# Rescheduling the tail of the mLSTM mixer: gate filler spread, two-part last head norm, output projection interleaved with the last head's transposes

A Trainium2 kernel in raw Bass, reviewed for correctness before it was run.

## The reference

~~~python
import jax, jax.numpy as jnp
from jax import lax
import numpy as np
D_MODEL = 1024
BATCH = 1
SEQ = 512
DEPTH = 2
DEC_BATCH = 1
DEC_SEQ = 256
PAST_LEN = 128
N_MIXERS = 2
N_A = (DEPTH + 1) // 2
N_B = DEPTH // 2
CHUNK = 64
EPS = 1e-6
MLSTM_HEADS = 4
MLSTM_QK = D_MODEL // 2
MLSTM_V = D_MODEL
MLSTM_DK = MLSTM_QK // MLSTM_HEADS
MLSTM_DV = MLSTM_V // MLSTM_HEADS
MLSTM_IN = 2 * MLSTM_QK + 2 * MLSTM_V + 4 * MLSTM_HEADS
M_INIT = -1e30
GLA_HEADS = 4
GLA_K = D_MODEL // 2
GLA_V = D_MODEL
GLA_DK = GLA_K // GLA_HEADS
GLA_DV = GLA_V // GLA_HEADS
GLA_RANK = 16
GLA_TAU = 16.0
GLA_IN = 2 * GLA_K + 2 * GLA_V + 2 * GLA_RANK
D_FF = ((8 * D_MODEL // 3 + 255) // 256) * 256
kernel_name = "bidir_mlstm_gla_hybrid_encoder"
def _rmsnorm(x, g):
    xf = x.astype(jnp.float32)
    y = xf * lax.rsqrt(jnp.mean(xf * xf, axis=-1, keepdims=True) + EPS)
    return (y * g.astype(jnp.float32)).astype(x.dtype)
def _heads(a, n_heads):
    b, t, _ = a.shape
    return a.reshape(b, t, n_heads, -1).transpose(0, 2, 1, 3)
def _merge_heads(a):
    b, n, t, d = a.shape
    return a.transpose(0, 2, 1, 3).reshape(b, t, n * d)
def _to_chunks(a):
    b, h, t = a.shape[:3]
    a = a.reshape((b, h, t // CHUNK, CHUNK) + a.shape[3:])
    return jnp.moveaxis(a, 2, 0)
def _from_chunks(a):
    a = jnp.moveaxis(a, 0, 2)
    return a.reshape(a.shape[:2] + (a.shape[2] * a.shape[3],) + a.shape[4:])
def _flip(a):
    return jnp.flip(a, axis=2)
def _mlstm_scan(q, k, v, ig, lf):
    bsz, nh, _, dk = q.shape
    dv = v.shape[-1]
    causal = jnp.tril(jnp.ones((CHUNK, CHUNK), dtype=bool))
    def step(carry, inp):
        C, n, m = carry
        qc, kc, vc, ic, fc = inp
        b = jnp.cumsum(fc, axis=-1)
        dmat = jnp.where(causal, b[..., :, None] - b[..., None, :] + ic[..., None, :], -jnp.inf)
        m_inter = b + m[..., None]
        m_t = jnp.maximum(m_inter, jnp.max(dmat, axis=-1))
        w_inter = jnp.exp(m_inter - m_t)
        s = jnp.einsum('bhtd,bhjd->bhtj', qc, kc) * jnp.exp(dmat - m_t[..., None])
        num = (w_inter[..., None] * jnp.einsum('bhtd,bhdv->bhtv', qc, C)
               + jnp.einsum('bhtj,bhjv->bhtv', s, vc))
        den = w_inter * jnp.einsum('bhtd,bhd->bht', qc, n) + jnp.sum(s, axis=-1)
        hc = num / jnp.maximum(jnp.abs(den), jnp.exp(-m_t))[..., None]
        g_last = b[..., -1]
        wk_log = g_last[..., None] - b + ic
        m_new = jnp.maximum(g_last + m, jnp.max(wk_log, axis=-1))
        w_c = jnp.exp(g_last + m - m_new)
        kw = kc * jnp.exp(wk_log - m_new[..., None])[..., None]
        C = w_c[..., None, None] * C + jnp.einsum('bhjd,bhjv->bhdv', kw, vc)
        n = w_c[..., None] * n + jnp.sum(kw, axis=-2)
        return (C, n, m_new), hc
    init = (jnp.zeros((bsz, nh, dk, dv), jnp.float32),
            jnp.zeros((bsz, nh, dk), jnp.float32),
            jnp.full((bsz, nh), M_INIT, jnp.float32))
    _, hs = lax.scan(step, init, (_to_chunks(q), _to_chunks(k), _to_chunks(v),
                                  _to_chunks(ig), _to_chunks(lf)))
    return _from_chunks(hs)
def _gla_scan(q, k, v, lg):
    bsz, nh, _, dk = q.shape
    dv = v.shape[-1]
    causal = jnp.tril(jnp.ones((CHUNK, CHUNK), dtype=bool))
    def step(S, inp):
        qc, kc, vc, gc = inp
        bc = jnp.cumsum(gc, axis=-2)
        qe = qc * jnp.exp(bc)
        ke = kc * jnp.exp(-bc)
        a = jnp.where(causal, jnp.einsum('bhtd,bhjd->bhtj', qe, ke), 0.0)
        o = jnp.einsum('bhtd,bhdv->bhtv', qe, S) + jnp.einsum('bhtj,bhjv->bhtv', a, vc)
        b_last = bc[..., -1, :]
        kd = kc * jnp.exp(b_last[..., None, :] - bc)
        S = jnp.exp(b_last)[..., None] * S + jnp.einsum('bhjd,bhjv->bhdv', kd, vc)
        return S, o
    init = jnp.zeros((bsz, nh, dk, dv), jnp.float32)
    _, os_ = lax.scan(step, init, (_to_chunks(q), _to_chunks(k), _to_chunks(v), _to_chunks(lg)))
    return _from_chunks(os_)
def _mlstm_mixer(h, w_in, b_gate, head_g, w_out):
    bsz, t, _ = h.shape
    f32 = jnp.float32
    proj = h @ w_in
    q, k, v, o, gt = jnp.split(proj, [MLSTM_QK, 2 * MLSTM_QK, 2 * MLSTM_QK + MLSTM_V,
                                      2 * MLSTM_QK + 2 * MLSTM_V], axis=-1)
    q = _heads(q, MLSTM_HEADS).astype(f32) * (MLSTM_DK ** -0.5)
    k = _heads(k, MLSTM_HEADS).astype(f32)
    v = _heads(v, MLSTM_HEADS).astype(f32)
    gt = (gt + b_gate).astype(f32).reshape(bsz, t, 4, MLSTM_HEADS).transpose(2, 0, 3, 1)
    ig_f, fg_f, ig_b, fg_b = gt[0], gt[1], gt[2], gt[3]
    h_f = _mlstm_scan(q, k, v, ig_f, jax.nn.log_sigmoid(fg_f))
    h_b = _flip(_mlstm_scan(_flip(q), _flip(k), _flip(v), _flip(ig_b),
                            _flip(jax.nn.log_sigmoid(fg_b))))
    hs = _rmsnorm(h_f + h_b, head_g.reshape(MLSTM_HEADS, 1, MLSTM_DV))
    y = _merge_heads(hs) * jax.nn.sigmoid(o.astype(f32))
    return y.astype(h.dtype) @ w_out
def _gla_mixer(h, w_in, w_a2, b_a, head_g, w_out):
    f32 = jnp.float32
    proj = h @ w_in
    q, k, v, r, a_f, a_b = jnp.split(proj, [GLA_K, 2 * GLA_K, 2 * GLA_K + GLA_V,
                                            2 * GLA_K + 2 * GLA_V,
                                            2 * GLA_K + 2 * GLA_V + GLA_RANK], axis=-1)
    q = _heads(q, GLA_HEADS).astype(f32) * (GLA_DK ** -0.5)
    k = _heads(k, GLA_HEADS).astype(f32)
    v = _heads(v, GLA_HEADS).astype(f32)
    lg_f = jax.nn.log_sigmoid((a_f @ w_a2[0] + b_a[0]).astype(f32)) / GLA_TAU
    lg_b = jax.nn.log_sigmoid((a_b @ w_a2[1] + b_a[1]).astype(f32)) / GLA_TAU
    lg_f = _heads(lg_f, GLA_HEADS)
    lg_b = _heads(lg_b, GLA_HEADS)
    o_f = _gla_scan(q, k, v, lg_f)
    o_b = _flip(_gla_scan(_flip(q), _flip(k), _flip(v), _flip(lg_b)))
    os_ = _rmsnorm(o_f + o_b, head_g.reshape(GLA_HEADS, 1, GLA_DV))
    y = _merge_heads(os_) * jax.nn.silu(r.astype(f32))
    return y.astype(h.dtype) @ w_out
def _swiglu(h, w_gu, w_down):
    g, u = jnp.split(h @ w_gu, 2, axis=-1)
    return (jax.nn.silu(g) * u) @ w_down
def _trunk(x, norm_mix_g, norm_ffn_g, norm_final_g,
           mlstm_w_in, mlstm_b_gate, mlstm_head_g, mlstm_w_out,
           gla_w_in, gla_w_a2, gla_b_a, gla_head_g, gla_w_out,
           ffn_w_gu, ffn_w_down):
    for i in range(DEPTH):
        h = _rmsnorm(x, norm_mix_g[i])
        j = i // N_MIXERS
        if i % N_MIXERS == 0:
            x = x + _mlstm_mixer(h, mlstm_w_in[j], mlstm_b_gate[j], mlstm_head_g[j], mlstm_w_out[j])
        else:
            x = x + _gla_mixer(h, gla_w_in[j], gla_w_a2[j], gla_b_a[j], gla_head_g[j], gla_w_out[j])
        h = _rmsnorm(x, norm_ffn_g[i])
        x = x + _swiglu(h, ffn_w_gu[i], ffn_w_down[i])
    return _rmsnorm(x, norm_final_g)
def setup_inputs(seed: int = 0) -> dict:
    key = jax.random.key(seed)
    ks = jax.random.split(key, 20)
    f32 = jnp.float32
    nrm = lambda k, s, sc: jax.random.normal(k, s, f32) * sc
    gate_offset = jnp.repeat(jnp.array([0.0, 3.0, 0.0, 3.0], f32), MLSTM_HEADS)
    return {
        "x_prompt": nrm(ks[0], (BATCH, SEQ, D_MODEL), 1.0),
        "x_sample": nrm(ks[1], (DEC_BATCH, DEC_SEQ, D_MODEL), 1.0),
        "norm_mix_g": 1.0 + nrm(ks[2], (DEPTH, D_MODEL), 0.02),
        "norm_ffn_g": 1.0 + nrm(ks[3], (DEPTH, D_MODEL), 0.02),
        "norm_final_g": 1.0 + nrm(ks[4], (D_MODEL,), 0.02),
        "mlstm_w_in": nrm(ks[5], (N_A, D_MODEL, MLSTM_IN), D_MODEL ** -0.5),
        "mlstm_b_gate": gate_offset + nrm(ks[6], (N_A, 4 * MLSTM_HEADS), 0.1),
        "mlstm_head_g": 1.0 + nrm(ks[7], (N_A, MLSTM_V), 0.02),
        "mlstm_w_out": nrm(ks[8], (N_A, MLSTM_V, D_MODEL), MLSTM_V ** -0.5),
        "gla_w_in": nrm(ks[9], (N_B, D_MODEL, GLA_IN), D_MODEL ** -0.5),
        "gla_w_a2": nrm(ks[10], (N_B, 2, GLA_RANK, GLA_K), GLA_RANK ** -0.5),
        "gla_b_a": nrm(ks[11], (N_B, 2, GLA_K), 0.1),
        "gla_head_g": 1.0 + nrm(ks[12], (N_B, GLA_V), 0.02),
        "gla_w_out": nrm(ks[13], (N_B, GLA_V, D_MODEL), GLA_V ** -0.5),
        "ffn_w_gu": nrm(ks[14], (DEPTH, D_MODEL, 2 * D_FF), D_MODEL ** -0.5),
        "ffn_w_down": nrm(ks[15], (DEPTH, D_FF, D_MODEL), D_FF ** -0.5),
    }
def reference(x_prompt, x_sample, norm_mix_g, norm_ffn_g, norm_final_g,
              mlstm_w_in, mlstm_b_gate, mlstm_head_g, mlstm_w_out,
              gla_w_in, gla_w_a2, gla_b_a, gla_head_g, gla_w_out,
              ffn_w_gu, ffn_w_down):
    y_prompt = _trunk(x_prompt, norm_mix_g, norm_ffn_g, norm_final_g,
                      mlstm_w_in, mlstm_b_gate, mlstm_head_g, mlstm_w_out,
                      gla_w_in, gla_w_a2, gla_b_a, gla_head_g, gla_w_out,
                      ffn_w_gu, ffn_w_down)
    y_sample = _trunk(x_sample, norm_mix_g, norm_ffn_g, norm_final_g,
                      mlstm_w_in, mlstm_b_gate, mlstm_head_g, mlstm_w_out,
                      gla_w_in, gla_w_a2, gla_b_a, gla_head_g, gla_w_out,
                      ffn_w_gu, ffn_w_down)
    return (y_prompt, y_sample)
_drawn_inputs = setup_inputs
def setup_inputs(seed=0):
    import zlib
    import numpy as np
    out = dict(_drawn_inputs(seed))
    spreads = {}
    factors = {'norm_ffn_g': 2.774,
     'norm_final_g': 2.872,
     'mlstm_head_g': 3.997,
     'gla_b_a': 2.954,
     'gla_head_g': 6.312}
    for name, (base, spread) in spreads.items():
        noise = np.random.default_rng([zlib.crc32(name.encode()), seed]).standard_normal(out[name].shape)
        drawn = base * np.exp(spread * noise) if base else spread * noise
        out[name] = __import__('jax').numpy.asarray(drawn.astype(out[name].dtype))
    for name, factor in factors.items():
        out[name] = (out[name] * factor).astype(out[name].dtype)
    return out
~~~

## The kernel before

This version passed the check below.

Parts that the change does not touch are left out, as marked.

~~~python
from contextlib import ExitStack
import concourse.bass as bass
from concourse import mybir
F32 = mybir.dt.float32
F32R = mybir.dt.float32r
ALU = mybir.AluOpType
ACT = mybir.ActivationFunctionType
P = 128
SEQS = (512, 256)
T = sum(SEQS)
HT = T // 2
TT = T // P
D = 1024
KC = D // P
NH = 4
DK = 128
DV = 256
QK = NH * DK
DFF = 2816
W = 256
EPS = 1e-6
M_INIT = -1e30
GLA_TAU = 16.0
RANK = 16
PIVOT = P // 2 - 1
BLOCKS = (8, 8, 6)
PAIRS = 25
PQ, PK, PVAL, PO, POUT = 0, 1, 2, 4, 6
PGU, PDN = (8, 14, 20), (12, 18, 23)
FFP = sum(BLOCKS) // 2
X_BANK = [(1, 2, 3, 4, 5, 6, 7, 1), (5, 6, 7, 2, 3, 5, 6, 7)]
NORM_S = (0, 32, 48, 80)
Y_S = (16, 64)
FIRST_T = (0, 0, 0, 0, 4, 4)
LAST_T = (3, 3, 3, 3, 5, 5)
OUTS = [(0, 0), (0, 1), (0, 2), (0, 3), (1, 3), (1, 2), (1, 1), (1, 0), (0, 4), (0, 5), (1, 5), (1, 4)]
TURN_AT, SCORES_AT = (4, 6), 7
OUT_BANKS = [6 + i % 2 for i in range(12 * NH)]
GATE_BANK = 4
MAXIMA_AT = (1, 4, 8)
MAXIMA_BANKS = [(7, 6, 5)] + [(5, 5, 5)] * (NH - 1)
M_FILL = ((8, 8, 8, 0, 8, 8, 8, 0, 8, 8, 8, 24),) * 3 + ((12, 12, 12, 12, 0, 0, 0, 0, 0, 0, 0, 0),)
OUT_AT = (7, 8, 9, 10)
PIECES = [[(0, j) for j in range(4)], [(1, j) for j in range(4)], [(0, 4), (0, 5), (1, 4), (1, 5)]]
UPD = ((0, 1, 2, 4), (3, 2, 1, 5))
TURN = (7, 2, 3, 7)
KEY_BANK = (7, 3)
LOGIT_BANK = [((3, 7), (3, 7))] * 2 + [((0, 1), (2, 5))] * 2
def span(d, j):
    if d == 0:
        return j * P, (LAST_T[j] + 1 - j) * P
    return FIRST_T[j] * P, (j + 1 - FIRST_T[j]) * P
def offsets():
    out, at = {}, [0, 0]
    for d in range(2):
# ... lines 56 to 60 left out
OFF, PW = offsets()
def build(nc, x_prompt, x_sample, norm_mix_g, norm_ffn_g, norm_final_g,
# ... lines 63 to 69 left out
    with ExitStack() as ctx:
        def sb(name, shape, dt=F32, to=ctx):
            return to.enter_context(nc.sbuf_tensor(name, shape, dt))
        def sem(name):
            return ctx.enter_context(nc.semaphore(name))
# ... lines 75 to 93 left out
        x_keep = nc.dram_tensor("x_keep", [P, KC, T], F32).ap()
# ... lines 95 to 132 left out
        HV = 2 * T + TT * (DV + 1)
        HR = -(-HV // 4) * 4
# ... lines 135 to 156 left out
        bank = [ctx.enter_context(nc.psum_tensor(f"bank{i}", [P, 512], F32)) for i in range(8)]
# ... lines 158 to 209 left out
        def _(sp):
# ... lines 211 to 235 left out
            def keep_x(L):
                sp.wait_ge(ht_ready, NORM_S[2 * L] + 16)
                sp.dma_start(x_keep[:, :, :], xT[:, :, :]).then_inc(x_kept, 16)
            def bring_x(n):
# ... lines 240 to 247 left out
            for L in range(2):
# ... lines 249 to 256 left out
                for h in range(NH):
                    load_gate(L, h)
                sp.wait_ge(w_lo_ready, 2 * (q0 + POUT))
                load_out(L, 0, w_out[L][:, :, 0:W])
                sp.wait_ge(x_kept, 16 * (L + 1))
# ... lines 262 to 302 left out
        def _(pe):
            def mm(out, lhsT, rhs, start, stop):
                return nc.tensor.matmul(out, lhsT, rhs, start=start, stop=stop)
            def side_by_side(groups, parts, half, kdim, before=None, k_from=0, k_end=True):
                r_hi, r_lo = parts
                lasts = []
# ... lines 309 to 322 left out
            a_of = (lambda k: a_hi[:, k, :]), (lambda k: a_lo[:, k, :])
            def tile_begin(q, s):
                pe.wait_ge(w_lo_ready, 2 * q + s + 1)
                pe.wait_ge(taken[s], 4 * q)
            def of_tile(s, g):
                cs = slice(g % 2 * P, (g % 2 + 1) * P)
                return bank[4 * s + g][:, 0:HT], lambda k: w_hi[s][:, k, cs], lambda k: w_lo[s][:, k, cs]
            def tile_group(s, g, parts, kdim, before=None):
                last, = side_by_side([of_tile(s, g)], parts, g // 2, kdim, before)
                last.then_inc(mm_done[s], 1)
            def tile_seq(q, s, parts, kdim, before=(None,) * 4, hook=None):
                hook = hook or {}
                tile_begin(q, s)
# ... lines 336 to 352 left out
            def x_chunks(half):
                for t in range(3):
                    pe.wait_ge(x_loaded[3 * half + t], 16)
                for c in range(KC):
# ... lines 357 to 361 left out
                    if half:
                        pe.wait_ge(x_taken, max(8, j - 4))
                    for t in range(3):
                        last = nc.tensor.transpose(bank[X_BANK[half][c]][:, t * P:(t + 1) * P],
                                                   xs[:, 3 * half + t, c * P:(c + 1) * P], ident[:, :])
                    last.then_inc(x_t, 1)
                    if j == 3:
                        sum_squares(0, 0)
            x_chunks(0)
            x_chunks(1)
            def y_before(L, half):
                def before(k):
                    pe.wait_ge(lo_ready, Y_S[L] + 4 * (k // 2) + 2 * half + k % 2 + 1)
                return before
            def first_out(L, g, k0, k1):
                for last in side_by_side([of_tile(0, g)], y_of, g // 2, k1, y_before(L, g // 2), k0, k1 == KC):
                    last.then_inc(mm_done[0], 1)
            def gate_filler(q0):
                at = [0]
                def fill(n):
                    for _ in range(n):
                        unit, step = divmod(at[0], 3 * KC)
                        h, g = divmod(unit, 4)
                        k, part = divmod(step, 3)
                        if step == 0:
                            if g == 0:
                                pe.wait_ge(w_lo_ready, 2 * (q0 + PO) + h + 1)
                            if unit == 0:
                                pe.wait_ge(taken[1], 4 * (q0 + PO))
# ... lines 391 to 397 left out
                        if step == 3 * KC - 1:
                            last.then_inc(mm_done[h % 2], 1)
                        at[0] += 1
                return fill
            def mlstm(q0):
                fill = gate_filler(q0)
                def scores(h, tiles):
                    if h and tiles[0] == 0:
                        pe.wait_ge(p_ready, 12 * (h - 1) + 8)
                        if h >= 2:
                            pe.wait_ge(ht_ready, Y_S[0] + 4 * (h - 1))
                    if tiles[0] == 4:
                        pe.wait_ge(exp_done, 12 * (h + 1))
# ... lines 411 to 427 left out
                def output(h, i):
# ... lines 429 to 431 left out
                    if n >= 2:
                        pe.wait_ge(fin_done, n - 1)
                    else:
                        pe.wait_ge(exp_done, 8)
                    pe.wait_ge(p_ready, 12 * h + (t + 1 if i < 4 else 8 if i < 8 else 12))
                    js = range(FIRST_T[t], t + 1) if d == 0 else range(t, LAST_T[t] + 1)
                    for j in js:
                        at_c = OFF[d, j] + t * P - span(d, j)[0]
                        last = mm(bank[b][:, 0:DV + 1], decay[h % 2][:, d, at_c:at_c + P],
                                  v_all[:, h, j, :], j == js[0], j == js[-1])
                    last.then_inc(pv_ready, 1)
                def turn(h, g, b):
                    half, cc = g // 2, g % 2
                    pe.wait_ge(hsn_done, TT * (h + 1))
                    for t in range(3):
                        last = nc.tensor.transpose(bank[b][:, t * P:(t + 1) * P],
                                                   hs_m[h % 2][:, 3 * half + t, cc * P:(cc + 1) * P], ident[:, :])
                    last.then_inc(tr_ready, 1)
                pe.wait_ge(v_ones, 1)
                maxima(0, 0)
                pe.wait_ge(taken[0], 4 * (q0 + PO))
                scores(0, range(3))
                pe.wait_ge(taken[1], 4 * (q0 + PO))
                maxima(0, 1)
                maxima(0, 2)
                scores(0, (3,))
# ... lines 458 to 460 left out
                for h in range(NH):
                    for i in range(12):
# ... lines 463 to 465 left out
                        if h and i in TURN_AT:
                            pe.wait_ge(p_ready, 12 * h + 8)
                            for g in range(2):
                                turn(h - 1, 2 * TURN_AT.index(i) + g, 2 * TURN_AT.index(i) + g)
                        if h + 1 < NH and i == SCORES_AT:
                            scores(h + 1, range(4))
                        fill(M_FILL[h][i])
                        if h == NH - 1 and i in OUT_AT:
                            g = OUT_AT.index(i)
                            if g == 0:
                                tile_begin(q0 + POUT, 0)
                            pe.wait_ge(ht_ready, Y_S[0] + 4 * (h - 1) + g + 1)
                            first_out(0, g, 0, 4)
                    if h + 1 < NH:
                        scores(h + 1, (4, 5))
                pe.wait_ge(ht_ready, Y_S[0] + 4 * (NH - 1))
                pe.wait_ge(taken[1], 4 * (q0 + POUT))
                return lambda g: turn(NH - 1, g, 4 + g)
            def logit(h, d, half, b):
                mm(bank[b][:, 0:HT], w_a2[:, d, h * DK:(h + 1) * DK], rows_g[:, halves[half]], True, True
                   ).then_inc(z_ready, 1)
            def gla(q0):
                fill = gate_filler(q0)
                def gate_logits(h):
                    pe.wait_ge(state_step, 8 * (h - 1))
                    for half in range(2):
                        logit(h, 0, half, LOGIT_BANK[h][0][half])
                    pe.wait_ge(a_taken, 3 * (h - 1))
                    if h >= 3:
                        pe.wait_ge(ht_ready, Y_S[1] + 4 * (h - 3) + 2)
                    pe.wait_ge(hsn_done, TT * (NH + h - 2) + 2)
                    for half in range(2):
                        logit(h, 1, half, LOGIT_BANK[h][1][half])
                def chunk_scores(h, g):
                    if g < 2 and h >= 2:
                        pe.wait_ge(ht_ready, Y_S[1] + 4 * (h - 2) + 2 + g)
                    if g == 0 and h:
                        pe.wait_ge(a_taken, 3 * h)
                        pe.wait_ge(z_taken, 4 * min(h + 2, NH))
                    if g == 1 and h:
                        pe.wait_ge(kt_taken, 2 * h)
# ... lines 507 to 516 left out
                def keys_by_token(h, d):
                    if d == 0 and h:
                        pe.wait_ge(hsn_done, TT * (NH + h))
                    if d == 1:
                        pe.wait_ge(a_taken, 3 * h + 2)
# ... lines 522 to 525 left out
                def updates(h, d):
                    pe.wait_ge(kt_taken, 2 * h + d + 1)
                    if d == 0:
                        pe.wait_ge(z_taken, 4 * min(h + 2, NH))
                        if h:
                            pe.wait_ge(hsn_done, TT * (NH + h - 1) + 4)
                    if d == 1:
                        pe.wait_ge(z_taken, 4 * min(h + 2, NH))
                        pe.wait_ge(state_step, 8 * h)
                    for i, t in enumerate(UPD[d]):
# ... lines 536 to 539 left out
                def outputs(h, g):
# ... lines 541 to 544 left out
                    if g == 2 and h:
                        pe.wait_ge(ht_ready, Y_S[1] + 4 * h)
                    for i in range(2):
                        t = 2 * g + i
# ... lines 549 to 556 left out
                    last.then_inc(o_mm, 1)
                def turn(h, g, b):
                    half, cc = g // 2, g % 2
                    pe.wait_ge(hsn_done, TT * (NH + h) + 3 * (half + 1))
                    for t in range(3):
                        last = nc.tensor.transpose(bank[b][:, t * P:(t + 1) * P],
# ... lines 563 to 565 left out
                for h in range(NH):
# ... lines 567 to 591 left out
                    if h:
                        pe.wait_ge(kt_taken, 2 * h + 2)
                        turn(h - 1, 2, TURN[2])
                        pe.wait_ge(ht_ready, Y_S[1] + 4 * (h - 1) + 1)
                        turn(h - 1, 3, TURN[3])
                    fill(24)
# ... lines 598 to 600 left out
                    else:
                        fill(24)
                        outputs(h, 1)
                        outputs(h, 2)
                pe.wait_ge(taken[1], 4 * (q0 + POUT))
                pe.wait_ge(a_taken, 3 * NH)
                return lambda g: turn(NH - 1, g, 4 + g)
            for L in range(2):
# ... lines 609 to 611 left out
                def gates_and(half, gs=()):
# ... lines 613 to 621 left out
                    for last in lasts[1:]:
                        last.then_inc(mm_done[0], 1)
                tile_begin(q0, 0)
                if L == 0:
# ... lines 626 to 648 left out
                for i in range(2):
                    for s in range(2):
                        tile_begin(i + q0 + PVAL, s)
                        for t in range(TT):
# ... lines 653 to 658 left out
                            if t % 2 == 1:
                                last.then_inc(mm_done[s], 2 if t == TT - 1 else 1)
                        if L == 1 and i == 1:
                            for half in range(2):
# ... lines 663 to 666 left out
                        for t in range(TT):
                            last = nc.tensor.transpose(bank[3 + 4 * (t // 3)][:, (t % 3) * 100:(t % 3 + 1) * 100],
                                                       g_cols[0:100, t * P:(t + 1) * P], ident[0:100, 0:100])
                        last.then_inc(cols_t, 1)
                    if i == 0 and L == 1:
                        for half in range(2):
                            pe.wait_ge(z_taken, half + 1)
                            logit(0, 1, half, 3 + 4 * half)
                if L == 0:
                    pe.wait_ge(cols_ready, 2)
                last_turn = (mlstm if L == 0 else gla)(q0)
                q = q0 + POUT
                if L == 1:
                    tile_begin(q, 0)
                for k0, k1 in ((0 if L else 4, KC - 2), (KC - 2, KC)):
                    for g in range(4):
                        if k1 < KC and g >= 2:
                            last_turn(2 * g - 4)
                            last_turn(2 * g - 3)
                        first_out(L, g, k0, k1)
                pe.wait_ge(ht_ready, Y_S[L] + 4 * NH)
                tile_seq(q, 1, y_of, KC)
                def first_sum(q, e):
                    pe.wait_ge(taken[0], 4 * (q + 1))
                    sum_squares(e, 0)
                tile_seq(q + 1, 0, y_of, KC)
                tile_seq(q + 1, 1, y_of, KC, hook={2: lambda: first_sum(q + 1, e + 1)})
                for b, nb in enumerate(BLOCKS):
                    n_pairs = nb // 2
                    start = 0
                    if b == 0:
                        q = q0 + PGU[0]
                        for half in range(2):
                            for s in range(2):
# ... lines 701 to 703 left out
                                if s == 0:
                                    for last in side_by_side([of_tile(0, g) for g in gs], h_of, half, KC,
                                                             parts_of(e + 1, half)):
                                        last.then_inc(mm_done[0], 1)
                                else:
                                    tile_group(1, gs[0], h_of, KC)
# ... lines 710 to 760 left out
        def _(act):
            def split(q, s, wait=True):
                act.wait_ge(raw_loaded[s], 16 * (q + 1))
                if wait:
                    act.wait_ge(mm_done[s], 4 * q)
                nc.scalar.copy(w_hi[s][:, :, :], raw[s][:, :, :]).then_inc(w_hi_ready, 1)
            def split_gate(L, h):
                n = PAIRS * L + PO
                act.wait_ge(raw_loaded[h % 2], 16 * (n + h // 2 + 1))
                act.wait_ge(mm_done[(h + 1) % 2 if h else 0], 4 * (n + (h + 1) // 2))
                nc.scalar.copy(w_hi[0][:, :, :], raw[0][:, :, :]).then_inc(w_hi_ready, 1)
            def take_gate(L, u):
# ... lines 773 to 780 left out
            def high(s, out):
                act.wait_ge(ht_ready, s + 1)
                nc.scalar.copy(out, ht[:, s % 4, :]).then_inc(hi_ready, 1)
            def log_exp_table():
                nc.scalar.preload_act_table_set("natural_log_exp_and_others")
            def norm_rstd(e, half):
                act.wait_ge(ss_done, 2 * e + half + 1)
                nc.scalar.activation(rstd[:, half, :], bank[3 * half][:, 0:HT], ACT.Ln,
                                     bias=eps_col[:, 0:1], scale=1.0 / D).then_inc(ln_done, 1)
                act.wait_ge(ln_done, 2 * e + half + 1)
                nc.scalar.activation(rstd[:, half, :], rstd[:, half, :], ACT.Exp, scale=-0.5).then_inc(rstd_done, 1)
            def norm_high(e, half, chunks=range(KC)):
                for c in chunks:
                    high(NORM_S[e] + 8 * half + c, h_hi[:, c, halves[half]])
            def norm(e, q):
                log_exp_table()
                norm_rstd(e, 0)
                norm_high(e, 0)
                split(q, 1)
                norm_rstd(e, 1)
                norm_high(e, 1)
            def y_high(L, h, g):
                high(Y_S[L] + 4 * h + g, y_hi[2 * h + g % 2][:, halves[g // 2]])
            def take(q, s, g, b=None):
                act.wait_ge(mm_done[s], 4 * q + (g + 1))
                return bank[4 * s + g if b is None else b][:, 0:HT]
            def head_norm(h, hs, order, taken):
                for n, t in enumerate(order):
                    taken(t)
                    if n:
                        act.wait_ge(hsq_done, TT * h + n)
                    nc.scalar.activation(junk[:, :], hs[:, t, :], ACT.Square,
                                         accum_out=head_sq[:, h % 2, t:t + 1]).then_inc(hsq_done, 1)
                act.wait_ge(hsq_done, TT * (h + 1))
                nc.scalar.activation(head_rstd[:, h % 2, :], head_sq[:, h % 2, :], ACT.Ln,
                                     bias=eps_col[:, 0:1], scale=1.0 / DV).then_inc(hln_done, 1)
                act.wait_ge(hln_done, h + 1)
                nc.scalar.activation(head_rstd[:, h % 2, :], head_rstd[:, h % 2, :], ACT.Exp,
                                     scale=-0.5).then_inc(hrstd_done, 1)
                act.wait_ge(hrstd_done, h + 1)
                for t in range(TT):
                    nc.scalar.mul(hs[:, t, :], hs[:, t, :], head_rstd[:, h % 2, t:t + 1]).then_inc(hsn_done, 1)
            def mlstm():
                log_exp_table()
                act.wait_ge(cols_ready, 2)
                def decays(h, piece):
                    n = 3 * h + piece
                    act.wait_ge(cm_ready, n + 1)
                    if h >= 2:
                        act.wait_ge(pv_ready, 12 * (h - 1))
                    if h == 1:
                        act.wait_ge(x_kept, 16)
                    for d, j in PIECES[piece]:
                        t0, w = span(d, j)
                        c0 = t0 if piece < 2 else t0 - 512 + 256 * d
                        nc.scalar.activation(decay[h % 2][:, d, OFF[d, j]:OFF[d, j] + w],
                                             bank[MAXIMA_BANKS[h][piece]][:, c0:c0 + w],
                                             ACT.Exp, bias=cols[:, j, 32 * d + h:32 * d + h + 1],
                                             scale=-1.0).then_inc(exp_done, 1)
                for piece in range(3):
                    decays(0, piece)
                take_gate(0, 0)
                take_gate(0, 1)
                for h in range(NH):
# ... lines 845 to 856 left out
                    else:
                        act.wait_ge(mm_done[1], 4 * POUT)
                        split(POUT, 0)
                        y_high(0, h - 1, 0)
                        y_high(0, h - 1, 1)
                    gate_function(0, h)
                    if more:
                        decays(h + 1, 2)
                    if h:
                        y_high(0, h - 1, 2)
                        y_high(0, h - 1, 3)
                    if more:
                        take_gate(0, 4 * h + 4)
                        take_gate(0, 4 * h + 5)
                    order = (3, 2, 1, 0, 5, 4)
                    head_norm(h, hs_m[h % 2], order,
                              lambda t: act.wait_ge(fin_done, 12 * h + OUTS.index((1, t)) + 1))
                split(POUT, 1)
                for g in range(4):
                    y_high(0, NH - 1, g)
            def softplus(h, d, out):
                n = 2 * h + d
                act.wait_ge(z_abs, n + 1)
                nc.scalar.activation(out, out, ACT.Exp).then_inc(z_exp, 1)
                act.wait_ge(z_exp, n + 1)
                nc.scalar.activation(out, out, ACT.Ln, bias=ones[:, 0:1]).then_inc(z_ln, 1)
            def exponentials(h, d):
                sl = h % 2
                if h:
                    act.wait_ge(state_step, 4 * (2 * h - 1 + d))
# ... lines 887 to 890 left out
                nc.scalar.activation(step_exp[:, d], step_log[:, d, 1], ACT.Exp,
                                     scale=1.0 / GLA_TAU).then_inc(e_ready, 1)
                act.wait_ge(centred, 2 * h + d + 1)
                sums = bsum if h else b0_sum
                nc.scalar.activation(qe[:, sl, d, :], sums[:, d, :], ACT.Exp,
                                     scale=1.0 / GLA_TAU).then_inc(e_ready, 1)
                nc.scalar.activation(ke[:, sl, d, :], sums[:, d, :], ACT.Exp,
                                     scale=-1.0 / GLA_TAU).then_inc(e_ready, 1)
            def gla():
                def take_scores(h, g):
# ... lines 901 to 921 left out
                def output_norm(h, g):
                    n = 3 * h + g
                    ts = slice(2 * g, 2 * g + 2)
                    act.wait_ge(o_mm, n + 1)
                    for i in range(2):
                        act.wait_ge(hsq_done, TT * NH + 2 * n + i)
                        nc.scalar.activation(junk[:, :], bank[5 + g][:, i * DV:(i + 1) * DV], ACT.Square,
                                             accum_out=head_sq[:, h % 2, 2 * g + i:2 * g + i + 1]).then_inc(hsq_done, 1)
                    act.wait_ge(hsq_done, TT * NH + 2 * n + 2)
                    if h >= 2:
                        act.wait_ge(hsn_done, TT * (NH + h - 1))
                    nc.scalar.activation(head_rstd[:, h % 2, ts], head_sq[:, h % 2, ts], ACT.Ln,
                                         bias=eps_col[:, 0:1], scale=1.0 / DV).then_inc(hln_done, 1)
                    act.wait_ge(hln_done, NH + n + 1)
                    nc.scalar.activation(head_rstd[:, h % 2, ts], head_rstd[:, h % 2, ts], ACT.Exp,
                                         scale=-0.5).then_inc(hrstd_done, 1)
                for h in range(NH):
                    more = h + 1 < NH
                    take_scores(h, 0)
                    take_scores(h, 1)
                    take_keys(h, 0)
                    take_scores(h, 2)
                    take_keys(h, 1)
                    if h:
                        split_gate(1, h)
                        take_gate(1, 4 * h - 1)
# ... lines 948 to 970 left out
                    else:
# ... lines 972 to 977 left out
                        take_gate(1, 4 * h + 3)
                        act.wait_ge(mm_done[1], 4 * (PAIRS + POUT))
                        split(PAIRS + POUT, 0)
                        gate_function(1, h)
# ... lines 982 to 986 left out
            def input_squares(half):
                for t in range(3 * half, 3 * half + 3):
# ... lines 989 to 991 left out
                    nc.scalar.activation(w_hi[1][:, 0:D // W, :], xs[:, t, :].rearrange("p (k n) -> p k n", n=W),
                                         ACT.Square, accum_out=x_sq[:, t:t + 1]).then_inc(x_sq_done, 1)
            act.wait_ge(consts, 4)
            log_exp_table()
# ... lines 996 to 1011 left out
            for L in range(2):
# ... lines 1013 to 1029 left out
                def take_values(i, s):
                    for g in range(3):
                        act.wait_ge(mm_done[s], 4 * (q0 + PVAL + i) + (g + 1 + (g == 2)))
                        nc.scalar.copy(v_all[:, 2 * i + s, 2 * g:2 * g + 2, 0:DV],
                                       bank[4 * s + g][:, :].rearrange("p (t n) -> p t n", t=2)
                                       ).then_inc(taken[s], 2 if g == 2 else 1)
                split(q0 + PVAL, 1)
                if L == 0:
                    act.wait_ge(gate_rows, 2)
                    nc.scalar.activation(g_soft[64:100, :], g_pre[64:100, :], ACT.Abs).then_inc(gate_act, 1)
                    act.wait_ge(gate_act, 1)
                    nc.scalar.activation(g_soft[64:100, :], g_soft[64:100, :], ACT.Exp, scale=-1.0).then_inc(gate_act, 1)
                    act.wait_ge(gate_act, 2)
                    nc.scalar.activation(g_soft[64:100, :], g_soft[64:100, :], ACT.Ln,
                                         bias=ones[64:100, 0:1]).then_inc(gate_act, 1)
                    act.wait_ge(gate_dve, 11)
                    nc.scalar.activation(g_cols[64:100, :], g_log[0:36, :], ACT.Exp, scale=-1.0).then_inc(gate_act, 1)
                take_values(0, 0)
                split(q0 + PVAL + 1, 0)
# ... lines 1049 to 1096 left out
            for half in range(2):
                if half == 1:
                    act.wait_ge(taken[1], 8 * PAIRS)
                    nc.scalar.activation(sq_new[:, :], xT[:, KC - 1, halves[1]], ACT.Square).then_inc(last_sq, 1)
                ts = slice(3 * half, 3 * half + 3)
                act.wait_ge(tok_sum, half + 1)
                nc.scalar.activation(rms[:, 0, ts], bank[0 if half == 0 else 5][:, ts], ACT.Sqrt,
                                     bias=eps_col[:, 0:1], scale=1.0 / D).then_inc(rms_done, 1)
                for t in range(3 * half, 3 * half + 3):
                    act.wait_ge(rms_inv, half + 1)
# ... lines 1107 to 1110 left out
        def _(dve):
            V = nc.vector
# ... lines 1113 to 1123 left out
            def norm_half(e, half, chunks=range(KC)):
                dve.wait_ge(rstd_done, 2 * e + half + 1)
                for c in chunks:
                    s = NORM_S[e] + 8 * half + c
                    ring(s)
                    V.scalar_tensor_tensor(out=ht[:, s % 4, :], in0=xT[:, c, halves[half]], scalar=gain[e][:, c:c + 1],
                                           in1=rstd[:, half, :], op0=ALU.mult, op1=ALU.mult).then_inc(ht_ready, 1)
            def add_residual(q, s, g, c):
                dve.wait_ge(mm_done[s], 4 * q + (g + 1))
                dve.wait_ge(taken[s], 4 * q + g)
                hs = halves[g // 2]
# ... lines 1135 to 1139 left out
                V.tensor_tensor(x, x, src, ALU.add).then_inc(taken[s], 1)
            def y_take(L, h, g, b):
                s = Y_S[L] + 4 * h + g
                c = 2 * h + g % 2
# ... lines 1144 to 1146 left out
                V.scalar_tensor_tensor(out=ht[:, s % 4, :], in0=bank[b][:, 0:HT], scalar=head_g[L][:, c:c + 1],
                                       in1=o_gate[:, c, halves[g // 2]], op0=ALU.mult,
                                       op1=ALU.mult).then_inc(ht_ready, 1)
            def mlstm():
                row = (lambda d, h: 32 * d + h)
# ... lines 1152 to 1162 left out
                def denominator(n):
# ... lines 1164 to 1166 left out
                    def largest():
                        dve.wait_ge(pv_ready, n + 1)
                        if n >= 2:
                            dve.wait_ge(fin_done, n - 1)
                        V.tensor_scalar(dn[:, 0:1], b[:, DV:DV + 1], -1.0, cols[:, t, r:r + 1], ALU.mult, ALU.max
                                        ).then_inc(den_step, 1)
                    def inverse():
                        dve.wait_ge(den_step, 3 * n + 1)
                        V.tensor_scalar(dn[:, 0:1], b[:, DV:DV + 1], dn[:, 0:1], None, ALU.max).then_inc(den_step, 1)
                        dve.wait_ge(den_step, 3 * n + 2)
                        V.reciprocal(dn[:, 1:2], dn[:, 0:1]).then_inc(den_step, 1)
                    return largest, inverse
                def finish(n):
# ... lines 1180 to 1183 left out
                    if d == 0:
                        if n >= 24:
                            dve.wait_ge(tr_ready, 4 * (n // 12 - 1))
                        V.tensor_scalar(out, b[:, 0:DV], dn[:, 1:2], None, ALU.mult).then_inc(fin_done, 1)
                    else:
                        dve.wait_ge(fin_done, 12 * (n // 12) + OUTS.index((0, t)) + 1)
                        V.scalar_tensor_tensor(out=out, in0=b[:, 0:DV], scalar=dn[:, 1:2], in1=out,
                                               op0=ALU.mult, op1=ALU.add).then_inc(fin_done, 1)
                for piece in range(2):
                    for k in range(4):
# ... lines 1194 to 1210 left out
                            for k in range(4):
                                weights(h + 1, k, 0)
                        if h == NH - 1 and i == 6:
                            split(POUT, 0)
                        largest()
                        if i and not after_scores:
                            finish(n - 1)
                        inverse()
                        if h + 1 < NH and i > SCORES_AT + 1:
                            for k in ((0, 1), (2,), (3,))[i - SCORES_AT - 2]:
                                weights(h + 1, k, 1)
                    finish(12 * h + 11)
                for g in range(4):
                    y_take(0, NH - 1, g, 4 + g)
                split(POUT, 1)
            def logits(h, d, banks, out):
                for half in range(2):
                    dve.wait_ge(z_ready, 4 * h + 2 * d + half + 1)
                    V.tensor_scalar(out[half], bank[banks[half]][:, 0:HT],
                                    b_a[:, 4 * d + h:4 * d + h + 1], None, ALU.add).then_inc(z_taken, 1)
            def minus_abs(h, d, z, out):
                dve.wait_ge(z_taken, 2 * (2 * h + d) + 2)
                V.scalar_tensor_tensor(out=out, in0=z, scalar=-1.0, in1=z, op0=ALU.mult, op1=ALU.min
                                       ).then_inc(z_abs, 1)
            def log_gates(h, d, z, soft, sums):
                dve.wait_ge(z_ln, 2 * h + d + 1)
                V.scalar_tensor_tensor(out=soft, in0=z, scalar=0.0, in1=soft, op0=ALU.min, op1=ALU.subtract
# ... lines 1238 to 1269 left out
            def gla():
# ... lines 1271 to 1277 left out
                        dve.wait_ge(first_state, 2 * n + i)
                        if i == 2:
                            dve.wait_ge(state_step, 4 * n + 2)
                        V.tensor_tensor(st, s_piv[:, d, i - 1, :], u[i], ALU.add).then_inc(state_step, 1)
                        dve.wait_ge(state_step, 4 * n + 2 * i - 1)
                        V.tensor_scalar(s_piv[:, d, i, :], st, f[i], None, ALU.mult).then_inc(state_step, 1)
                def sum_directions(h, g):
                    n = 3 * h + g
                    dve.wait_ge(a_masked, 2 * n + 2)
                    a = a_sb[:, g]
                    V.tensor_tensor(a[:, :, 0, :], a[:, :, 0, :], a[:, :, 1, :], ALU.add).then_inc(a_summed, 1)
                def take_outputs(h, g):
                    dve.wait_ge(hrstd_done, NH + 3 * h + g + 1)
                    if h >= 2:
                        dve.wait_ge(tr_ready, 16 + 4 * (h - 1))
                    for i in range(2):
                        t = 2 * g + i
                        V.tensor_scalar(hs_g[h % 2][:, t, :], bank[5 + g][:, i * DV:(i + 1) * DV],
                                        head_rstd[:, h % 2, t:t + 1], None, ALU.mult).then_inc(hsn_done, 1)
                def head_gates(h, d):
                    minus_abs(h, d, ke[:, h % 2, d, :], qe[:, h % 2, d, :])
                for d in range(2):
                    dve.wait_ge(e_ready, 3 * d + 3)
                    k_of_0 = ke[:, 0, d, :]
                    V.tensor_tensor(k_of_0, k_of_0, k_of[0], ALU.mult).then_inc(qk_ready, 1)
# ... lines 1303 to 1346 left out
            V.memset(ones[:, :], 1.0).then_inc(consts, 1)
            V.memset(eps_col[:, :], EPS).then_inc(consts, 1)
            dve.wait_ge(consts, 4)
            V.tensor_tensor(sel[:, :], ident[0:100, 0:36], ident[0:100, 64:100], ALU.add)
# ... lines 1351 to 1394 left out
            for L in range(2):
# ... lines 1396 to 1412 left out
                if L == 0:
# ... lines 1414 to 1440 left out
                    V.tensor_tensor(rows_m[64:100, :], g_soft[0:36, :], rows_m[0:36, :].bitcast(F32), ALU.subtract)
                    V.memset(v_all[:, :, :, DV:DV + 1], 1.0).then_inc(v_ones, 1)
                split(q0 + PVAL + 1, 0)
                if L == 0:
# ... lines 1445 to 1544 left out
        def _(pool):
            G = nc.gpsimd
# ... lines 1547 to 1661 left out
_INS = ["x_prompt", "x_sample", "norm_mix_g", "norm_ffn_g", "norm_final_g", "mlstm_w_in", "mlstm_b_gate",
        "mlstm_head_g", "mlstm_w_out", "gla_w_in", "gla_w_a2", "gla_b_a", "gla_head_g", "gla_w_out",
        "ffn_w_gu", "ffn_w_down"]
_OUTS = [(1, SEQS[0], D), (1, SEQS[1], D)]
def kernel(**inputs):
# ... lines 1667 to 1671 left out
    for name in _INS:
        a = _np.ascontiguousarray(inputs[name])
        arrays[f"in_{name}_dram"] = a
        args.append(nc.dram_tensor(f"in_{name}_dram", a.shape, mybir.dt.from_np(a.dtype), kind="ExternalInput").ap())
    for i, shape in enumerate(_OUTS):
        args.append(nc.dram_tensor(f"out_{i}_dram", shape, F32, kind="ExternalOutput").ap())
# ... lines 1678 to 1681 left out
~~~

## The change

The change aims to keep the tensor engine busy while the last mLSTM head is normalised. The last head's norm runs in two parts, so token tiles 0 to 2 can be transposed before the final two tiles are finished. The second output weight tile is split earlier, and its first two groups start accumulating in banks 4 and 5 while the last head's transposes share banks 6 and 7. Gate matmuls are spread over more output steps, and the first output tile starts one step earlier.

~~~diff
--- before.py
+++ after.py
@@ -38,10 +38,11 @@
 OUT_BANKS = [6 + i % 2 for i in range(12 * NH)]
 GATE_BANK = 4
 MAXIMA_AT = (1, 4, 8)
 MAXIMA_BANKS = [(7, 6, 5)] + [(5, 5, 5)] * (NH - 1)
-M_FILL = ((8, 8, 8, 0, 8, 8, 8, 0, 8, 8, 8, 24),) * 3 + ((12, 12, 12, 12, 0, 0, 0, 0, 0, 0, 0, 0),)
-OUT_AT = (7, 8, 9, 10)
+M_FILL = ((8, 8, 8, 4, 4, 8, 8, 0, 8, 8, 8, 24),) * 3 + ((8, 8, 8, 4, 10, 10, 0, 0, 0, 0, 0, 0),)
+OUT_AT = (6, 7, 8, 9)
+HN = NH + 1
 PIECES = [[(0, j) for j in range(4)], [(1, j) for j in range(4)], [(0, 4), (0, 5), (1, 4), (1, 5)]]
 UPD = ((0, 1, 2, 4), (3, 2, 1, 5))
 TURN = (7, 2, 3, 7)
 KEY_BANK = (7, 3)
@@ -372,11 +373,11 @@
             def y_before(L, half):
                 def before(k):
                     pe.wait_ge(lo_ready, Y_S[L] + 4 * (k // 2) + 2 * half + k % 2 + 1)
                 return before
-            def first_out(L, g, k0, k1):
-                for last in side_by_side([of_tile(0, g)], y_of, g // 2, k1, y_before(L, g // 2), k0, k1 == KC):
-                    last.then_inc(mm_done[0], 1)
+            def part_out(L, s, g, k0, k1):
+                for last in side_by_side([of_tile(s, g)], y_of, g // 2, k1, y_before(L, g // 2), k0, k1 == KC):
+                    last.then_inc(mm_done[s], 1)
             def gate_filler(q0):
                 at = [0]
                 def fill(n):
                     for _ in range(n):
@@ -441,9 +442,11 @@
                                   v_all[:, h, j, :], j == js[0], j == js[-1])
                     last.then_inc(pv_ready, 1)
                 def turn(h, g, b):
                     half, cc = g // 2, g % 2
-                    pe.wait_ge(hsn_done, TT * (h + 1))
+                    pe.wait_ge(hsn_done, TT * h + 3 * (half + 1))
+                    if h == NH - 1 and g >= 2:
+                        pe.wait_ge(ht_ready, Y_S[0] + 4 * h + g - 1)
                     for t in range(3):
                         last = nc.tensor.transpose(bank[b][:, t * P:(t + 1) * P],
                                                    hs_m[h % 2][:, 3 * half + t, cc * P:(cc + 1) * P], ident[:, :])
                     last.then_inc(tr_ready, 1)
@@ -474,14 +477,14 @@
                             g = OUT_AT.index(i)
                             if g == 0:
                                 tile_begin(q0 + POUT, 0)
                             pe.wait_ge(ht_ready, Y_S[0] + 4 * (h - 1) + g + 1)
-                            first_out(0, g, 0, 4)
+                            part_out(0, 0, g, 0, 4)
                     if h + 1 < NH:
                         scores(h + 1, (4, 5))
                 pe.wait_ge(ht_ready, Y_S[0] + 4 * (NH - 1))
                 pe.wait_ge(taken[1], 4 * (q0 + POUT))
-                return lambda g: turn(NH - 1, g, 4 + g)
+                return lambda g: turn(NH - 1, g, 6 + g % 2)
             def logit(h, d, half, b):
                 mm(bank[b][:, 0:HT], w_a2[:, d, h * DK:(h + 1) * DK], rows_g[:, halves[half]], True, True
                    ).then_inc(z_ready, 1)
             def gla(q0):
@@ -675,18 +678,37 @@
                 if L == 0:
                     pe.wait_ge(cols_ready, 2)
                 last_turn = (mlstm if L == 0 else gla)(q0)
                 q = q0 + POUT
-                if L == 1:
+                if L == 0:
+                    for g in range(4):
+                        part_out(0, 0, g, 4, 6)
+                    tile_begin(q, 1)
+                    part_out(0, 1, 0, 0, 6)
+                    last_turn(0)
+                    last_turn(1)
+                    part_out(0, 1, 1, 0, 6)
+                    part_out(0, 0, 0, 6, KC)
+                    part_out(0, 0, 1, 6, KC)
+                    last_turn(2)
+                    last_turn(3)
+                    part_out(0, 1, 0, 6, KC)
+                    part_out(0, 1, 1, 6, KC)
+                    part_out(0, 0, 2, 6, KC)
+                    part_out(0, 0, 3, 6, KC)
+                    pe.wait_ge(ht_ready, Y_S[0] + 4 * NH)
+                    tile_group(1, 2, y_of, KC)
+                    tile_group(1, 3, y_of, KC)
+                else:
                     tile_begin(q, 0)
-                for k0, k1 in ((0 if L else 4, KC - 2), (KC - 2, KC)):
-                    for g in range(4):
-                        if k1 < KC and g >= 2:
-                            last_turn(2 * g - 4)
-                            last_turn(2 * g - 3)
-                        first_out(L, g, k0, k1)
-                pe.wait_ge(ht_ready, Y_S[L] + 4 * NH)
-                tile_seq(q, 1, y_of, KC)
+                    for k0, k1 in ((0, KC - 2), (KC - 2, KC)):
+                        for g in range(4):
+                            if k1 < KC and g >= 2:
+                                last_turn(2 * g - 4)
+                                last_turn(2 * g - 3)
+                            part_out(1, 0, g, k0, k1)
+                    pe.wait_ge(ht_ready, Y_S[1] + 4 * NH)
+                    tile_seq(q, 1, y_of, KC)
                 def first_sum(q, e):
                     pe.wait_ge(taken[0], 4 * (q + 1))
                     sum_squares(e, 0)
                 tile_seq(q + 1, 0, y_of, KC)
@@ -803,24 +825,32 @@
                 high(Y_S[L] + 4 * h + g, y_hi[2 * h + g % 2][:, halves[g // 2]])
             def take(q, s, g, b=None):
                 act.wait_ge(mm_done[s], 4 * q + (g + 1))
                 return bank[4 * s + g if b is None else b][:, 0:HT]
-            def head_norm(h, hs, order, taken):
-                for n, t in enumerate(order):
-                    taken(t)
-                    if n:
-                        act.wait_ge(hsq_done, TT * h + n)
-                    nc.scalar.activation(junk[:, :], hs[:, t, :], ACT.Square,
-                                         accum_out=head_sq[:, h % 2, t:t + 1]).then_inc(hsq_done, 1)
-                act.wait_ge(hsq_done, TT * (h + 1))
-                nc.scalar.activation(head_rstd[:, h % 2, :], head_sq[:, h % 2, :], ACT.Ln,
-                                     bias=eps_col[:, 0:1], scale=1.0 / DV).then_inc(hln_done, 1)
-                act.wait_ge(hln_done, h + 1)
-                nc.scalar.activation(head_rstd[:, h % 2, :], head_rstd[:, h % 2, :], ACT.Exp,
-                                     scale=-0.5).then_inc(hrstd_done, 1)
-                act.wait_ge(hrstd_done, h + 1)
-                for t in range(TT):
-                    nc.scalar.mul(hs[:, t, :], hs[:, t, :], head_rstd[:, h % 2, t:t + 1]).then_inc(hsn_done, 1)
+            def head_norm(h, hs, parts, taken, between):
+                scaled = 0
+                n = 0
+                for k, part in enumerate(parts):
+                    for t in part:
+                        taken(t)
+                        if n:
+                            act.wait_ge(hsq_done, TT * h + n)
+                        n += 1
+                        nc.scalar.activation(junk[:, :], hs[:, t, :], ACT.Square,
+                                             accum_out=head_sq[:, h % 2, t:t + 1]).then_inc(hsq_done, 1)
+                    ts = slice(min(part), max(part) + 1)
+                    act.wait_ge(hsq_done, TT * h + n)
+                    nc.scalar.activation(head_rstd[:, h % 2, ts], head_sq[:, h % 2, ts], ACT.Ln,
+                                         bias=eps_col[:, 0:1], scale=1.0 / DV).then_inc(hln_done, 1)
+                    act.wait_ge(hln_done, h + k + 1)
+                    nc.scalar.activation(head_rstd[:, h % 2, ts], head_rstd[:, h % 2, ts], ACT.Exp,
+                                         scale=-0.5).then_inc(hrstd_done, 1)
+                    act.wait_ge(hrstd_done, h + k + 1)
+                    for t in range(scaled, TT if k == len(parts) - 1 else 3):
+                        nc.scalar.mul(hs[:, t, :], hs[:, t, :], head_rstd[:, h % 2, t:t + 1]).then_inc(hsn_done, 1)
+                    scaled = 3
+                    if k < len(parts) - 1:
+                        between()
             def mlstm():
                 log_exp_table()
                 act.wait_ge(cols_ready, 2)
                 def decays(h, piece):
@@ -867,12 +897,11 @@
                         y_high(0, h - 1, 3)
                     if more:
                         take_gate(0, 4 * h + 4)
                         take_gate(0, 4 * h + 5)
-                    order = (3, 2, 1, 0, 5, 4)
-                    head_norm(h, hs_m[h % 2], order,
-                              lambda t: act.wait_ge(fin_done, 12 * h + OUTS.index((1, t)) + 1))
-                split(POUT, 1)
+                    head_norm(h, hs_m[h % 2], [(3, 2, 1, 0, 5, 4)] if more else [(3, 2, 1, 0), (5, 4)],
+                              lambda t: act.wait_ge(fin_done, 12 * h + OUTS.index((1, t)) + 1),
+                              lambda: split(POUT, 1))
                 for g in range(4):
                     y_high(0, NH - 1, g)
             def softplus(h, d, out):
                 n = 2 * h + d
@@ -931,9 +960,9 @@
                     if h >= 2:
                         act.wait_ge(hsn_done, TT * (NH + h - 1))
                     nc.scalar.activation(head_rstd[:, h % 2, ts], head_sq[:, h % 2, ts], ACT.Ln,
                                          bias=eps_col[:, 0:1], scale=1.0 / DV).then_inc(hln_done, 1)
-                    act.wait_ge(hln_done, NH + n + 1)
+                    act.wait_ge(hln_done, HN + n + 1)
                     nc.scalar.activation(head_rstd[:, h % 2, ts], head_rstd[:, h % 2, ts], ACT.Exp,
                                          scale=-0.5).then_inc(hrstd_done, 1)
                 for h in range(NH):
                     more = h + 1 < NH
@@ -1219,11 +1248,11 @@
                         if h + 1 < NH and i > SCORES_AT + 1:
                             for k in ((0, 1), (2,), (3,))[i - SCORES_AT - 2]:
                                 weights(h + 1, k, 1)
                     finish(12 * h + 11)
+                split(POUT, 1)
                 for g in range(4):
-                    y_take(0, NH - 1, g, 4 + g)
-                split(POUT, 1)
+                    y_take(0, NH - 1, g, 6 + g % 2)
             def logits(h, d, banks, out):
                 for half in range(2):
                     dve.wait_ge(z_ready, 4 * h + 2 * d + half + 1)
                     V.tensor_scalar(out[half], bank[banks[half]][:, 0:HT],
@@ -1286,9 +1315,9 @@
                     dve.wait_ge(a_masked, 2 * n + 2)
                     a = a_sb[:, g]
                     V.tensor_tensor(a[:, :, 0, :], a[:, :, 0, :], a[:, :, 1, :], ALU.add).then_inc(a_summed, 1)
                 def take_outputs(h, g):
-                    dve.wait_ge(hrstd_done, NH + 3 * h + g + 1)
+                    dve.wait_ge(hrstd_done, HN + 3 * h + g + 1)
                     if h >= 2:
                         dve.wait_ge(tr_ready, 16 + 4 * (h - 1))
                     for i in range(2):
                         t = 2 * g + i
~~~

## The check

The check is the build for the chip, then a run in the instruction-level simulator with its race detector on. The run must end, and the outputs must be finite and agree with the reference within bounds. The ways it can end:

A. it passes
B. a data race: two accesses to the same memory (SBUF, PSUM or DRAM) that nothing orders, a PSUM bank conflict among them
C. a semaphore race: a wait that different increments can meet, or an increment or clear that is not ordered with a wait and can change what the wait sees
D. deadlock or hang: instructions wait on each other for ever, whether the build finds the cycle, the simulator stops, or the run times out
E. NaN or inf turns up in an output or on the way
F. wrong values: finite, but they differ from the reference by more than the check allows
G. a read of memory that was never written or still holds another tile's data, or an access out of bounds
H. the build refuses the kernel: no space, an operand or instruction that the hardware rules do not allow, or a check of the builder such as low-precision accumulation
I. the chip stops the program with an error

## The review, before the run

**Banks 6 and 7 (highest risk).** The last head's outputs alternate over these banks. Steps 10 and 11 (n = 46, 47) hold tiles (1,5) and (1,4). `turn(3, 0, 6)` now waits only for `hsn_done` 18 + 3 = 21, which the first norm part reaches after finish 43. `output(3, 11)` waits for `fin_done` 46, so finishes 46 and 47 may still be reading.

The order comes from `tile_begin(q, 1)`, placed before `last_turn(0)`. It needs `w_lo_ready` 14, which DVE raises in `split(POUT, 1)`. That split now follows `finish(12 * h + 11)` in DVE program order. The kernel already relies on later DVE increments covering earlier DVE work: the un-incremented write of `rows_m` is followed by `v_ones`. This closes.

**Reuse of 6 and 7.** Turns 2 and 3 wait for `Y_S[0] + 4 * h + g - 1`, that is 29 and 30, so `y_take` 0 and 1 have read the banks. `tile_group(1, 2)` and `(1, 3)` follow the wait for 32, so takes 2 and 3 are done.

**Banks 4 and 5.** Bank 4 is free at `taken[1]` 24. Bank 5 held maxima and, as inferred, the late scores. `output(3, 8..11)` waits for `p_ready` 48, which covers their consumption.

**Banks 0 to 3.** Step 6 begins output group 0 after turns 2 and 3. Each group waits for `y_take(2, g)`. No bank holds two open accumulation groups, so the PSUM page's rule that a start clears a whole bank's bits does no harm here.

**Cycle check.** ACT finishes tiles 3, 2, 1, 0 (`fin_done` 44) and then splits POUT,1. DVE finishes 47 and splits its low part. PE passes `tile_begin` and turns 0 and 1, and DVE takes them. ACT meanwhile finishes tiles 5 and 4 (`fin_done` 48) and makes the high parts. PE adds k = 6, 7 and turns 2 and 3. No wait in the visible code points back.

At step 6 PE wants `w_lo_ready` 13. DVE makes it at i == 6 before `largest()`, after ACT's split, which needs `mm_done[1]` 24. The filler reaches that at step 5.

**Filler counts.** Each early row still sums to 96 and the last to 48. With 48 steps before the loop, inferred from `take_gate(0, 0)` and `(0, 1)`, that makes 384 = 16 units of 24. The fourth gate unit now opens at step 3, before the maxima of step 4. ACT must therefore take the third unit before `decays(h + 1, 1)`. That order is not shown, but it is the chronological one.

**Semaphore totals.** `hln_done` and `hrstd_done` reach 5 instead of 4 after layer 0. `HN` shifts both visible later waits. Inside the last head they are `h + k + 1` = 4 and 5. `hsq_done` and `hsn_done` still rise by 6 per head. `mm_done[0]` and `mm_done[1]` rise in order g = 0, 1, 2, 3, as `add_residual` expects.

**Norm parts.** Slices 0:4 and 4:6 cover all six reciprocals. Tiles 0 to 2 are scaled first, and tile 3 with the second part. A turn of half 0 reads only tiles 0 to 2. While ACT runs the last head's first part, DVE may still write tiles 4 and 5, which are different bytes.

**Low parts of y.** `y_before` guards every partial group. The two final `tile_group` calls need no hook, because `part_out(0, 0, 3, 6, KC)` has already waited for the last `lo_ready` value.

**Layer 1.** The same ranges, banks and waits as before. No shape, dtype or arithmetic changes.

**Least trust.** Weight slot 1 is idle during the gates (`split_gate` uses `raw[0]`) and probably lends its memory to mixer buffers. Writing `w_hi[1]` and `w_lo[1]` before the last turns is safe only if `hs_m[1]` is not there. The `x_kept` wait in `decays` at h == 1 suggests the index-1 buffers lie in `xT`. The load of `raw[1]` must also not wait for the last turns. The old ACT order, with its split before the last `y_high`, suggests it does not.

Chances: A 76, B 9, C 2, D 8, E 1, F 2, G 1, H 1, I 0.
Forecast: A.

## The result

The version passed the check. It also gave the right result on a Trainium2 chip.

## Why

**Banks 6 and 7.** The last two output steps of head 3 are n = 46 and n = 47, in banks 6 and 7 by `6 + i % 2`. The new turns write the same banks: `turn(NH - 1, g, 6 + g % 2)`. Turn 0 waits only for `hsn_done` 18 + 3 = 21, which ACT reaches after `fin_done` 44. The tensor engine's own `fin_done` wait at n = 47 is for 46. Neither covers the DVE reads of finishes 46 and 47.

What covers them is `tile_begin(q, 1)`, placed before `last_turn(0)`. It waits for `w_lo_ready` 2 * 6 + 1 + 1 = 14. DVE's `split(POUT, 1)` now comes right after the loop that ends with `finish(12 * h + 11)`, so its increment follows both reads in DVE order. The body of that split is left out; that it raises `w_lo_ready` is inferred from its use. Had `tile_begin(q, 1)` come after `last_turn(0)`, no visible wait would have ordered the transposes after those reads (not run).

**DVE split before the takes.** On the tensor engine, `tile_begin(q, 1)` precedes `last_turn(0)`. In the earlier DVE order, `y_take` 0 preceded `split(POUT, 1)`. Keeping that order would have put the tensor engine at `tile_begin` waiting for DVE's split, with DVE at `y_take` 0 waiting for turn 0. That is a cycle (not run; the `tr_ready` wait inside `y_take` is inferred). The diff moves the split ahead of the takes and so avoids it.

**Second use of banks 6 and 7.** Turns 2 and 3 wait for `Y_S[0] + 4 * h + g - 1`, which is 29 and 30. Those are the increments of `y_take` 0 and 1, the readers of banks 6 and 7. Then `pe.wait_ge(ht_ready, Y_S[0] + 4 * NH)` is 32, so takes 2 and 3 are over before `tile_group(1, 2, y_of, KC)` and `tile_group(1, 3, y_of, KC)` write. The tensor engine is also held before turn 2 by `part_out(0, 0, 0, 6, KC)` and `part_out(0, 0, 1, 6, KC)`, whose `y_before` waits are for `lo_ready` 29 and 30. If a low part is made only after its take, as its use suggests (the code is left out), these waits order takes 0 and 1 before turns 2 and 3 as well, so the new waits are not the sole cover.

**Early half turns.** `TT * h + 3 * (half + 1)` is enough because ACT scales tiles in rising order, and turns of half 0 read tiles 0 to 2 only. The last head's first part squares tiles 3, 2, 1, 0, takes the slice 0:4 and scales 0 to 2. The second takes 4:6 and scales 3 to 5. Each tile is scaled once, and `hsn_done` still rises by 6.

**Counts after layer 0.** `hln_done` and `hrstd_done` now reach 5. Both visible layer 1 waits use `HN`. With `NH` left in either, that wait would have passed one increment early (not run).

**Gate steps.** The first three rows of `M_FILL` sum to 96 and the last to 48. With the inferred 48 before the loop this gives 384, or 16 units of 24. The last row ends at step 5, so `mm_done[1]` can reach 24 before step 6, where DVE's `split(POUT, 0)` and the first `part_out(0, 0, g, 0, 4)` need it.

**What is not settled.** ACT's order between gate takes and decays is left out, as are the loads and the memory behind weight slot 1. The pass shows that they fit this schedule; it does not show which wait makes them fit.

## On a chip

The check counts a PSUM bank conflict as a data race. On a chip, the Trainium skill's page "PSUM — Partial Sum Buffer" says, two engines that meet in one bank and quadrant raise an error, and colliding reads mostly return wrong data. This version also gave the right result on a chip; nothing shown says how many runs that was, or how close finishes 46 and 47 come to the first turns.

## The review in hindsight

The forecast was right. The step that decided it was seeing that `hsn_done` 21 does not cover finishes 46 and 47, then finding the order in `tile_begin(q, 1)` and the moved DVE split. The counts for 29, 30, 32 and for `HN` closed the next places.

One inference was weak. The review said of the load of `raw[1]`: "The old ACT order, with its split before the last `y_high`, suggests it does not." In the earlier version the last turns needed no `y_high` of head 3, so a load that waited for those turns would not have deadlocked there. That order therefore proves nothing. In the new version the same wait would have closed a cycle through `tile_begin(q, 1)`, so it is the pass that rules it out.

The review also treated `w_hi[1]` and `w_lo[1]` alike. The earlier version already let ACT write `w_hi[1]` right after the norm, and the shown body of `split` has no wait for the turns. The write of `w_lo[1]` moved from after the takes to before them. The write of `w_hi[1]` moved too, from after the whole last norm (`fin_done` 48) to between its parts (`fin_done` 44), so outputs 45 to 47 may still be reading `decay[1]` and `v_all` when it starts; the review did not name those buffers.

## What to carry to other kernels

When a reused bank loses its obvious wait, name the last reader by number and find which later increment of that reader's engine, carried by an engine instruction or a drain and not by a nop alone, the new writer waits for, directly or through other engines' waits. When a wait on one engine moves ahead of work that another engine needs, check that the engine which supplies the wait does not itself wait for that work first, or the two can block each other. When a loop gains an increment in one trip, shift every later absolute wait on that semaphore, as `HN` does here.
